# A change to a kernel

A Trainium2 kernel in Tile. Each change is traced through the code before it is run; then its result is given, and at the end why.

## The inputs

From the reference program:

~~~python
D_MODEL = 1024
BATCH = 1
SEQ = 1024
DEPTH = 2
GRID_W = 64
CTX_LEN = 256
N_BRANCH = 4
BRANCH_W = 256
EPS = 1e-6
ROPE_BASE = 10000.0
BLOCK = 128
NEG_INF = -1e30
POOL_WINDOWS = (2, 4, 8, 16)
POOL_GROUP = BRANCH_W // len(POOL_WINDOWS)
MLA_HEADS = 4
MLA_NOPE = 64
MLA_ROPE = 32
MLA_V = 64
MLA_Q_RANK = 192
MLA_KV_RANK = 128
DIFF_HEADS = 4
DIFF_QK = 32
DIFF_V = 2 * DIFF_QK
SWA_HEADS = 4
SWA_KV_HEADS = 2
SWA_HEAD = 64
SWA_WINDOW = 128
SPLITS = (
    ('pool_in', BRANCH_W),
    ('mla_cq', MLA_Q_RANK),
    ('mla_ckv', MLA_KV_RANK),
    ('mla_kr', MLA_ROPE),
    ('diff_q', DIFF_HEADS * 2 * DIFF_QK),
    ('diff_k', DIFF_HEADS * 2 * DIFF_QK),
    ('diff_v', DIFF_HEADS * DIFF_V),
    ('swa_q', SWA_HEADS * SWA_HEAD),
    ('swa_k', SWA_KV_HEADS * SWA_HEAD),
    ('swa_v', SWA_KV_HEADS * SWA_HEAD),
    ('gates', N_BRANCH * BRANCH_W),
    ('merge', N_BRANCH * D_MODEL),
)
IN_COLS = sum(w for _, w in SPLITS)
_drawn_inputs = setup_inputs
def setup_inputs(seed: int = 0) -> dict:
    key = jax.random.key(seed)
    ks = jax.random.split(key, 24)
    L = DEPTH
    def nrm(k, shape, s):
        return jax.random.normal(k, shape, jnp.float32) * s
    return {
        'x': nrm(ks[0], (BATCH, SEQ, D_MODEL), 1.0),
        'c': nrm(ks[1], (BATCH, D_MODEL), 1.0),
        'ctx': nrm(ks[2], (BATCH, CTX_LEN, D_MODEL), 1.0),
        'c_ctx': nrm(ks[3], (D_MODEL,), 1.0),
        'w_mod': nrm(ks[4], (L, D_MODEL, 3 * D_MODEL), 0.5 * D_MODEL ** -0.5),
        'b_mod': nrm(ks[5], (L, 3 * D_MODEL), 0.01),
        'g_pre': 1.0 + nrm(ks[6], (L, D_MODEL), 0.05),
        'g_post': 1.0 + nrm(ks[7], (L, D_MODEL), 0.05),
        'w_in': nrm(ks[8], (L, D_MODEL, IN_COLS), D_MODEL ** -0.5),
        'w_pool': nrm(ks[9], (L, len(POOL_WINDOWS), POOL_GROUP, POOL_GROUP), POOL_GROUP ** -0.5),
        's_pool': 1.0 + nrm(ks[10], (L, BRANCH_W), 0.05),
        'g_cq': 1.0 + nrm(ks[11], (L, MLA_Q_RANK), 0.05),
        'w_uq': nrm(ks[12], (L, MLA_Q_RANK, MLA_HEADS * (MLA_NOPE + MLA_ROPE)), MLA_Q_RANK ** -0.5),
        'g_ckv': 1.0 + nrm(ks[13], (L, MLA_KV_RANK), 0.05),
        'w_uk': nrm(ks[14], (L, MLA_KV_RANK, MLA_HEADS * MLA_NOPE), MLA_KV_RANK ** -0.5),
        'w_uv': nrm(ks[15], (L, MLA_KV_RANK, MLA_HEADS * MLA_V), MLA_KV_RANK ** -0.5),
        'lam_q1': nrm(ks[16], (L, DIFF_QK), 0.1),
        'lam_k1': nrm(ks[17], (L, DIFF_QK), 0.1),
        'lam_q2': nrm(ks[18], (L, DIFF_QK), 0.1),
        'lam_k2': nrm(ks[19], (L, DIFF_QK), 0.1),
        'g_diff': 1.0 + nrm(ks[20], (L, DIFF_V), 0.05),
        'sink': nrm(ks[21], (L, SWA_HEADS), 0.5),
        'w_br': nrm(ks[22], (L, N_BRANCH, BRANCH_W, D_MODEL), BRANCH_W ** -0.5),
        'w_out': nrm(ks[23], (L, D_MODEL, D_MODEL), D_MODEL ** -0.5),
    }
def setup_inputs(seed=0):
    import zlib
    import numpy as np
    out = dict(_drawn_inputs(seed))
    spreads = {}
    factors = {'b_mod': 3.038,
     'g_post': 2.801,
     's_pool': 3.756,
     'g_cq': 8.0,
     'g_ckv': 8.0,
     'lam_q1': 4.642,
     'lam_q2': 5.247,
     'lam_k2': 5.109,
     'g_diff': 4.497,
     'sink': 64.0}
    for name, (base, spread) in spreads.items():
        noise = np.random.default_rng([zlib.crc32(name.encode()), seed]).standard_normal(out[name].shape)
        drawn = base * np.exp(spread * noise) if base else spread * noise
        out[name] = __import__('jax').numpy.asarray(drawn.astype(out[name].dtype))
    for name, factor in factors.items():
        out[name] = (out[name] * factor).astype(out[name].dtype)
    return out
~~~

## The kernel

This version passes the check below. Parts that the changes do not touch are left out, as marked.

~~~python
import math
from contextlib import ExitStack
import concourse.bass as bass
import concourse.tile as tile
from concourse import mybir
from concourse._compat import with_exitstack
F = mybir.dt.float32
R = mybir.dt.float32r
AF = mybir.ActivationFunctionType
ALU = mybir.AluOpType
AX = mybir.AxisListType
DRAM = bass.MemoryType.DRAM
PSUM = bass.MemoryType.PSUM
D = 1024
# ... lines 15 to 17 left out
NT = T // 128
KT = D // 128
EPS = 1e-6
DEPTH = 2
# ... lines 22 to 26 left out
def kernel_body(ctx: ExitStack, tc: tile.TileContext, A: dict, out: bass.AP):
    nc = tc.nc
    def pool(name, bufs, es=ctx, **kw):
        if "space" not in kw:
            kw["reuse_waits"] = "tile"
        return es.enter_context(tc.tile_pool(name=name, bufs=bufs, **kw))
# ... lines 33 to 39 left out
    def act(o, i, func=AF.Copy, **kw):
        return nc.scalar.activation(out=o, in_=i, func=func, **kw)
    def tt(o, a, b, op, e=None):
        return (e or nc.vector).tensor_tensor(out=o, in0=a, in1=b, op=op)
# ... lines 44 to 46 left out
    def ts(o, a, s1, s2=None, op0=ALU.mult, op1=None, e=None):
# ... lines 48 to 54 left out
    def dma(o, i, e=None):
        o, i = (a.bitcast(F) if a.dtype == R else a for a in (o, i))
        (e or nc.sync).dma_start(out=o, in_=i)
# ... lines 58 to 65 left out
    dma(kc, A["consts"])
# ... lines 67 to 90 left out
    mv = dram.tile([4, 128, NT, 128], R, name="mv")
    dqd = dram.tile([8, 2, 32, T], R, name="dqd")
    dkd = dram.tile([2, 8, 32, T], R, name="dkd")
    dvd = dram.tile([4, 128, NT, 128], R, name="dvd")
    sqd = dram.tile([2, 4, 64, T], R, name="sqd")
    skd = dram.tile([2, 2, 64, T], R, name="skd")
    svd = dram.tile([2, 128, NT, 128], R, name="svd")
    rsd = dram.tile([2 * NT, 128], F, name="rsd")
    rdd = dram.tile([4, 4 * NT, 128], F, name="rdd")
    cc = kc[:, 208:224].rearrange("p (k c) -> p k c", c=2)
    cs = const.tile([128, KT, 2], F, name="cs")
    act(cs, cc, AF.Sigmoid)
    tt(cs, cs, cc, ALU.mult)
    class Mod:
        def __init__(self, l):
            self.l = l
            o = 128 + 40 * l
            self.b, self.gpr, self.gpo = kc[:, o:o + 24], kc[:, o + 24:o + 32], kc[:, o + 32:o + 40]
            ts(self.b[:, 8:16], self.b[:, 8:16], 1.0, op0=ALU.add)
            self.ab = const.tile([128, 3, KT, 2], F, name=f"ab{l}")
            self.gt = const.tile([128, 2, KT], F, name=f"gt{l}")
        def put(self, j, v, cols=slice(0, 2)):
            a, k = divmod(j, KT)
            b = self.b[:, j:j + 1]
            if a == 0:
                ts(self.ab[:, 0, k], v, b, op0=ALU.add)
            elif a == 1:
                ts(self.ab[:, 1, k, cols], v, b, self.gpr[:, k:k + 1], ALU.add, ALU.mult)
            else:
                ts(self.gt[:, :, k], v, b, self.gpo[:, k:k + 1], ALU.add, ALU.mult)
    mods = [Mod(l) for l in range(DEPTH)]
    def dot(jk, a, b, start, o):
        nc.vector.tensor_tensor_reduce(out=jk, in0=a, in1=b, scale=1.0, scalar=start, op0=ALU.mult, op1=ALU.add,
                                       accum_out=o)
    class Later:
        def __init__(self):
            self.now = 0.0
            self.gens = []
        def add(self, gen, delay):
            self.gens.append([gen, self.now + delay])
        def tick(self, us):
            self.now += us
            while self.gens and self.gens[0][1] <= self.now:
                g = self.gens[0]
                d = next(g[0], None)
                if d is None:
                    self.gens.pop(0)
                    if self.gens:
                        self.gens[0][1] = max(self.gens[0][1], g[1])
                else:
                    g[1] += d
        def drain(self):
            while self.gens:
                self.tick(1.0)
        def upto(self, done):
            while not done():
                self.tick(1.0)
# ... lines 148 to 190 stand in the diff
        pc = ps_o.tile([128, 512], F, name="acc", tag="acc")[:, 0:nt]
        for i in range(nt):
            nc.tensor.matmul(pc[:, i:i + 1], acc[:, i * 128:(i + 1) * 128], ones[:, 0:1], start=True, stop=True)
        rs = p.tile([128, 4], F, name="crs", tag="crs")[:, 0:nt]
        ts(rs, pc, 1.0 / D, EPS, ALU.mult, ALU.add)
        tt(rs, rs, nhalf[:, 0:nt], ALU.pow, nc.gpsimd)
        return rs
    def square_ones(p):
        o = p.tile([128, 128], F, name="sq1", bufs=1)
        nc.gpsimd.memset(o, 1.0)
        return o
    def spread(rs, n, p, sq1):
        nt = n // 128
        dg = p.tile([128, 4, 128], F, name="dg", tag="dg", bufs=1)
        for i in range(nt):
            ts(dg[:, i], ident, rs[:, i:i + 1])
        rb = ps_t.tile([128, 4, 128], F, name="pt", tag="pt").rearrange("p a b -> p (a b)")
        for i in range(nt):
            nc.tensor.matmul(rb[:, i * 128:(i + 1) * 128], sq1, dg[:, i], start=True, stop=True)
        return rb[:, 0:n]
    def sum_sq(acc, x, k, p, e=None):
        if k == 0:
            act(acc, x, AF.Square)
        else:
            q = p.tile([128, 512], F, name="sq", tag="sq", bufs=3)[:, 0:x.shape[-1]]
            act(q, x, AF.Square)
            tt(acc, acc, q, ALU.add, e)
    class Stream:
        def __init__(self):
            self.p = pool("ws", 2)
            self.cur = {}
        def load(self, key, tiles=None, e=nc.gpsimd, use=None):
            l, i = key
            if use is not None:
                key = key + (use,)
            if key in self.cur:
                return
            m = 96 if i == W_X else 128
            raw = self.p.tile([128, KT, 128], F, name="wraw", tag="wraw")[:, :, 0:m]
            if i >= W_O:
                src = A["w_out"][l, i - W_O]
            else:
                off = l * (54 * WT + 128 * 8 * 96) + i * WT
                src = A["w_in"][off:off + 128 * 8 * m].rearrange("(p k c) -> p k c", p=128, k=KT)
            dma(raw, src)
            wh, wl = tiles or [self.p.tile([128, KT, 128], R, name=n, tag=n) for n in ("wh", "wl")]
            split(raw, wh[:, :, 0:m], wl[:, :, 0:m], e)
            self.cur[key] = (wh, wl, m)
        def group(self, key, ps, c0, n, ks, xh=None, xl=None):
            wh, wl, m = self.cur[key]
            mm3(ps, lambda k: wh[:, k, 0:m], lambda k: wl[:, k, 0:m],
                xh or (lambda k: H(0, k, c0, n)), xl or (lambda k: H(1, k, c0, n)), ks, KT)
        def body(self, key, chunks, evac, keep=False, pre=None):
            m = self.cur[key][2]
            for c0, n in chunks:
                if pre:
                    pre(c0, n)
                ps = dense_ps(n, m)
# ... lines 249 to 255 left out
    class Dense:
        def __init__(self, l):
            self.l = l
            self.items = []
            self.gen = None
            self.owed = 0.0
            self.ticks = []
        def add(self, name, load, body):
            self.items.append((name, load, body))
        def tile(self, st, i, chunks, evac, pre=None):
            self.add(i, lambda: st.load((self.l, i)), lambda: st.body((self.l, i), chunks, evac, pre=pre))
        def step(self):
            while True:
                if self.gen is None:
                    if not self.items:
                        return None
                    name, load, body = self.items.pop(0)
                    if load:
                        load()
                    self.gen = body()
                    nxt = [it for it in self.items if it[1]]
                    if nxt:
                        nxt[0][1]()
                try:
                    c = next(self.gen)
                    for t in self.ticks:
                        t.tick(c)
                    return c
                except StopIteration:
                    self.gen = None
        def fill(self, us):
            self.owed += us
            while self.owed > 0:
                c = self.step()
# ... lines 290 to 293 left out
        def until(self, name):
            while any(it[0] == name for it in self.items):
                self.step()
            while self.gen is not None:
# ... lines 298 to 302 left out
    def startup(es, three, crow):
        p = pool("su", 2, es, side="right")
        sq1 = square_ones(p)
        m0 = mods[0]
        sums = p.tile([128, KT, 2], F, name="sums", bufs=1)
        x0 = h_tile(0, 1, F)
        x1a, x1b = (h_tile(a, 2, F).rearrange("p k n -> p (k n)").rearrange("p (k n) -> p k n", k=4) for a in range(2))
        jk = p.tile([128, D], F, name="jk", bufs=1)
        tiles = [p.tile([128, KT, 128], R, name=f"w2{i}", bufs=1) for i in range(2)]
        x2 = p.tile([128, KT, 256], F, name="x2", bufs=1)
# ... lines 313 to 316 left out
        def fetch(c0, n, ks=range(0, KT, 2)):
            for k in ks:
                x = x0 if c0 == 0 else x2 if c0 == SEQ else (x1a, x1b)[k // 4]
                j = k % 4 if c0 == 512 else k
                dma(x[:, j:j + 2], A["xt"][k:k + 2, :, c0:c0 + n].rearrange("k p n -> p k n"))
# ... lines 322 to 331 left out
        def finish(k, c0, n):
# ... lines 333 to 335 left out
            if c0:
                stt(x, x, a, rbs[c0], ALU.mult, ALU.mult)
# ... lines 338 to 343 left out
        def mod_load(k):
            if k < KT:
                mw[k] = p.tile([128, KT, 128], F, name="wmod", tag="wmod", bufs=3)
                dma(mw[k], A["w_mods"][k])
                wm[k] = p.tile([128, D], F, name="wmr", tag="wmr", bufs=WMB)
                dma(wm[k], A["w_modt"][0, 8 + k])
        rows = {}
        def mod_rows(k):
            if k < KT:
                w = mw.pop(k)
# ... lines 354 to 356 left out
                r = p.tile([2, 128], F, name="mrow", tag="mrow", bufs=1)
                act(r, ps[0:2, 0:128])
                rows[k] = r, ps
        def mod_run(k):
            if k < KT:
                r, ps = rows.pop(k)
                nc.tensor.transpose(ps[:, 256:258], r, ident[0:2, 0:2])
                m0.put(k, ps[:, 256:258])
                scale_dot(k, 0)
        def scale_dot(k, i):
            dot(jk, wm[k], crow[i], 0.0, sums[:, k, i:i + 1])
            m0.put(8 + k, sums[:, k, i:i + 1], slice(i, i + 1))
        fetch(*ALL[0])
        st.load((0, three[0]), None, nc.vector)
        mod_load(0)
        st.load((0, three[1]), None, nc.vector)
        mod_load(1)
        st.load((0, three[2]), tiles, nc.vector)
        mod_load(2)
        def silu_row(c):
            for g in range(2):
                act(crow[c][:, g * 512:g * 512 + 512], spread(cs[:, 4 * g:4 * g + 4, c], 512, p, sq1))
# ... lines 379 to 386 left out
        row = p.tile([128, 512], F, name="rbs", tag="nacc")
        act(row, rbs[0])
        for k in range(KT):
            x = X(k, 0)
            tt(x, x, row, ALU.mult, nc.gpsimd)
# ... lines 392 to 429 left out
    def layer(l, es_prev):
        qch = ALL if l == 0 else LAT
        nq = NT if l == 0 else 8
# ... lines 433 to 436 left out
        negm = {r: sta.tile([128, 4, nq], F, name=f"negm{r}") for r in (1, 2, 3)}
        ssum = {r: sta.tile([128, 4, nq], F, name=f"ssum{r}") for r in (1, 2, 3)}
# ... lines 439 to 457 left out
        def to_rows(src, w, dst, pst):
            nc.tensor.transpose(pst[0:w, 0:128], src, ident)
            rst = sta.tile([4 * NT, 128], F, name="rst", tag="rst")
            nc.vector.tensor_copy(out=rst[0:w], in_=pst[0:w, 0:128])
            dma(dst, rst[0:w])
        def stats(i, c0, n, pss):
# ... lines 464 to 471 left out
            w = NT if i == W_CKV else nq
            if (c0 + n) // 128 == w:
                v = rs[:, o:o + w]
                ts(v, pss[:, o:o + w], 1.0 / (128 if i == W_CKV else 192), EPS, ALU.mult, ALU.add)
                tt(v, v, nhalf[:, 0:w], ALU.pow, nc.gpsimd)
                yield 4.0
                to_rows(v, w, rsd[o:o + w], pss[:, 512 if i == W_CKV else 1024:])
        with ExitStack() as es:
            if l == 0:
                for t, ps in startup(es, three, [z0[:, 0:D], z1[:, 0:D]]):
# ... lines 482 to 503 left out
        def f32(tag, n):
            return p2.tile([128, {"t1": 528, "t2": 528}.get(tag, 512)], F, name=tag, tag=tag, bufs=1 if tag == "tab_S" else 2)[:, 0:n]
        def table(name, c0, n):
            t = f32("tab_" + name[0], n)
            dma(t, A[name][:, c0:c0 + n])
            return t
        def spl(src, dh, dl, scale=None):
            pp = slice(0, src.shape[0])
# ... lines 512 to 517 left out
            else:
                act(hi, src, scale=scale)
                stt(lo, src, scale, hi.bitcast(F), ALU.mult, ALU.subtract)
# ... lines 521 to 529 left out
        def roped(w, dst, chunks, scale, heads, hd, tabs):
            keep = {}
            def ev1(ps, c0, n):
                if c0 == 0:
                    vals.drain()
                    keep[0] = p2.tile([128, T], F, name="zt1", tag="zt1", bufs=1)
                act(keep[0][:, c0:c0 + n], ps, scale=scale)
            dense.tile(st, w, chunks, ev1)
            def ev2(ps, c0, n):
# ... lines 539 to 542 left out
                for half in range(2):
                    t1 = f32("t1", n)
                    t2 = f32("t2", n)
                    tt(t1, (z1_, z2)[half], ct, ALU.mult)
                    tt(t2, (z2, z1_)[half], sb, ALU.mult, nc.gpsimd)
                    tt(t1, t1, t2, (ALU.subtract, ALU.add)[half])
                    hs = slice(half * hd, half * hd + hd)
# ... lines 550 to 554 left out
        def values(w, dst, h0):
            keep = {}
            def ev(ps, c0, n):
                if c0 == 0:
                    vals.drain()
                    keep[0] = p2.tile([128, T], F, name="zt1", tag="zt1", bufs=1)
# ... lines 561 to 578 left out
        def keys_swa():
# ... lines 580 to 586 left out
            def rest(z, zs, tabs, c0, n):
                tt(z, z, tabs[0], ALU.mult)
                tt(zs, zs, tabs[1], ALU.mult, nc.gpsimd)
# ... lines 590 to 599 left out
        def pooled():
            LP = 8 + SEQ + 8 + CTX + 8
            H_, L_ = slice(64, 128), slice(0, 64)
            wph = p2.tile([128, 2, 128], R, name="wph", bufs=1)
            wpl = p2.tile([128, 2, 128], R, name="wpl", bufs=1)
            spc = p2.tile([128, 2], F, name="spc", bufs=1)
# ... lines 606 to 608 left out
            def weights():
                wpr = f32("zc", 256).rearrange("p (a b) -> p a b", a=2)
                nc.gpsimd.memset(wpr, 0.0)
                for g in range(4):
                    o = 64 * (g % 2)
                    dma(wpr[o:o + 64, g // 2, o:o + 64], A["w_pool"][l, g])
                split(wpr, wph, wpl)
                dma(spc, A["s_pool"][l].rearrange("(j p) -> p j", p=128))
            for j in range(2):
                def ev(ps, c0, n, j=j):
                    if c0 == 0:
# ... lines 620 to 622 left out
                        keep[j] = p2.tile([128, LP], F, name="up", tag="zt1", bufs=1)
# ... lines 624 to 626 left out
                def rest(j=j):
                    for c0, n in qch:
# ... lines 629 to 641 left out
                        dma(rc, A["rcnt"][j, :, c0:c0 + n])
                        t1 = f32("tab_S", n)
                        tt(t1, b[:, 8:8 + n], rc, ALU.mult)
# ... lines 645 to 669 left out
        def gcol(name, n0, n):
            t = p1.tile([128, 1], F, name=name + str(n0))
            dma(t[0:n], A[name][l, n0:n0 + n].unsqueeze(1))
            return t[0:n]
        def wsplit(name, r0, rows, cols):
            raw = f32("zc", cols)[0:rows]
            dma(raw, A[name][l, r0:r0 + rows])
            h = p1b.tile([128, cols], R, name=f"{name}{r0}h")[0:rows]
            lo = p1b.tile([128, cols], R, name=f"{name}{r0}l")[0:rows]
# ... lines 679 to 690 left out
        dma(c32, A["Cm"])
        kr = slice(64, 96)
        def key_rope():
            zs, t, sk = (lat_tile(i, F) for i in range(3))
            dma(sk[kr], A["Sk"][kr])
# ... lines 696 to 698 left out
            tt(t[kr], z1[kr], c32[kr], ALU.mult)
            tt(zs[kr], zs[kr], sk[kr], ALU.mult, nc.gpsimd)
# ... lines 701 to 708 left out
        def norm_row(which, c0, n):
            rb = p1b.tile([128, 512], F, name="rb", tag="rb", bufs=NB)[:, 0:n]
            dma(rb, rows_[which:which + 1, c0:c0 + n].broadcast_to([128, n]))
            return rb
        def normed(z, rows, g, rb, c0, n, h, lo):
            f = z[0:rows, c0:c0 + n]
            stt(f, f, g, rb[0:rows], ALU.mult, ALU.mult)
            split(f, h[0:rows, c0:c0 + n], lo[0:rows, c0:c0 + n])
# ... lines 717 to 719 left out
        def put(i, ps, n, dh, dl, scale=None):
            hi, lo = (x[:, 0:n] for x in stage(i))
            if scale is None:
                act(hi, ps)
                tt(lo, ps, hi.bitcast(F), ALU.subtract)
            else:
                act(hi, ps, scale=scale)
                stt(lo, ps, scale, hi.bitcast(F), ALU.mult, ALU.subtract)
            dh(hi)
            dl(lo)
        cnt_ = [0]
        def up_k(c0, n, j):
            cs_, ws = slice(c0, c0 + n), slice(j * 128, (j + 1) * 128)
# ... lines 733 to 736 left out
            put(cnt_[0], ps, n, lambda h: dma(heads_inner(mk[0, 2 * j:2 * j + 2, :, cs_]), h),
                lambda h: dma(heads_inner(mk[1, 2 * j:2 * j + 2, :, cs_]), h))
        def up_v(t0):
            ps = latent_ps(512)
            for i in range(2):
                ks, o = slice((t0 + i) * 128, (t0 + i + 1) * 128), ps[:, i * 256:i * 256 + 256]
# ... lines 743 to 753 left out
        qn = nq * 128
        def up_q(c0, n, j, zq=None):
            cs_, ws = slice(c0, c0 + n), slice(j * 128, (j + 1) * 128)
# ... lines 757 to 759 left out
            if j < 2:
                cnt_[0] += 1
                put(cnt_[0], ps, n, lambda h: dma(heads_inner(mq[0, 2 * j:2 * j + 2, 0:64, cs_]), h),
# ... lines 763 to 765 left out
        def up_all():
# ... lines 767 to 774 left out
            for i, (a, c) in enumerate(todo):
                for z, rows, g, h, lo in [((zkv, 128, gkv, kvh, kvl),), ((z0, 128, gq0, q0h, q0l), (z1, 64, gq1, q1h, q1l))][a]:
                    normed(z, rows, g, rb[i], *c, h, lo)
# ... lines 778 to 786 left out
            dma(sq, A["Sq"][:, 0:qn])
# ... lines 788 to 795 left out
            tt(zq, zq, c32[:, 0:qn], ALU.mult)
            tt(zs, zs, sq, ALU.mult, nc.gpsimd)
# ... lines 798 to 804 left out
            for a, x in enumerate((hi, lo)):
                for hf in range(2):
                    for h in range(4):
                        o = 64 * hf + 16 * h
                        dma(mq[a, h, 64 + 16 * hf:80 + 16 * hf, 0:qn], x[o:o + 16])
# ... lines 810 to 816 left out
        while ups.gens or ahead_.gens:
            dense.step()
# ... lines 819 to 825 left out
        dma(smask, A["smask"])
        lam = f32("t1", 128).rearrange("p (a c) -> p a c", a=4)
        for i, n in enumerate(("lam_q1", "lam_k1", "lam_q2", "lam_k2")):
            dma(lam[:, i], A[n][l:l + 1, :].broadcast_to([128, 32]))
        lt = f32("t2", 64).rearrange("p (a c) -> p a c", a=2)
        lv = lam.rearrange("p (a b) c -> p a b c", b=2)
        tt(lt, lv[:, :, 0], lv[:, :, 1], ALU.mult)
# ... lines 833 to 839 left out
        dma(sink, A["sink"][l:l + 1, :].broadcast_to([128, 4]))
# ... lines 841 to 853 left out
        def prob(nk):
            return kp.tile([128, T], F, name="P", tag="P", bufs=5)[:, 0:nk]
        pend = []
        last = {}
        def behind(ins, other):
            tc.add_manual_dep(ins.ins, other.ins.name, mybir.DependencyInfo(
                mybir.DependencyClass.NoSync, mybir.DependencyReason.DATA), reason="order")
        def pv_steps(Ps, vt, kts, dst):
# ... lines 862 to 877 left out
            def apply(g):
# ... lines 879 to 881 left out
                th, tl = st_.pop(g)
# ... lines 883 to 890 left out
            def step(g):
                if len(pend) == 2:
                    pend.pop(0)()
                turn(g)
                pend.append(lambda: apply(g))
            return [lambda g=g: step(g) for g in range(0, nk, 2)]
# ... lines 897 to 899 left out
        def key_tile():
            return kp.tile([128, T], R, name="kt", tag="kt", bufs=3)
# ... lines 902 to 905 left out
        def q_tile():
            return kp.tile([128, 2, 256], R, name="qt", tag="qt", bufs=2)
        def mla_units():
            for h in range(4):
# ... lines 910 to 915 left out
                for p, ch, kts in pairs:
                    def load(h=h, c0=p * 256):
                        qt = q_tile()
                        dma(qt[0:96], mq[:, h, :, c0:c0 + 256].rearrange("a d n -> d a n"))
                        return qt
                    def run(kv, qt, h=h, p=p, ch=ch, kts=kts):
                        kh, kl, vt = kv
                        Ps = []
                        k0, nk = kts[0] * 128, len(kts) * 128
                        def score(i):
                            ps = scores()
                            qs = slice(i * 128, (i + 1) * 128)
                            for b0, n in ch:
                                o = ps[:, b0 - k0:b0 - k0 + n]
                                ks = slice(b0, b0 + n)
                                nc.tensor.matmul(o, qt[0:96, 0, qs], kh[0:96, ks], start=True, stop=False)
                                nc.tensor.matmul(o, qt[0:96, 0, qs], kl[0:96, ks], start=False, stop=False)
                                nc.tensor.matmul(o, qt[0:96, 1, qs], kh[0:96, ks], start=False, stop=True)
                            P = prob(nk)
                            t = 2 * p + i
                            softmax(ps[:, 0:nk], P, negm[1][:, h, t:t + 1], ssum[1][:, h, t:t + 1])
                            Ps.append(P)
                        return ([lambda: score(0), lambda: score(1)],
                                lambda: pv_steps(Ps, vt, kts, lambda o: dma(yd[1][h, :, p * 256:p * 256 + 256], o)))
                    yield (1, h), keys, load, run
        def diff_units():
            for h in range(4):
# ... lines 943 to 952 left out
                for p, ch, kts in pairs:
                    def load(h=h, c0=p * 256):
                        qt = q_tile()
                        src = dqd[2 * h:2 * h + 2].rearrange("m a d n -> (a d) m n")[:, :, c0:c0 + 256]
                        for rep in range(2):
                            dma(qt[64 * rep:64 * rep + 64], src)
                        return qt
                    def run(kv, qt, h=h, p=p, ch=ch, kts=kts):
                        Ps, Pm = [], {}
                        k0, nk = kts[0] * 128, len(kts) * 128
                        def score(i, mp):
                            qs = slice(i * 128, (i + 1) * 128)
                            t = 2 * p + i
                            s1 = ssum[2][:, h, t:t + 1]
                            ps = scores()
                            for b0, n in ch:
                                last["s"] = nc.tensor.matmul(ps[:, b0 - k0:b0 - k0 + n], qt[:, mp, qs],
                                                             kv[mp][:, b0:b0 + n], start=True, stop=True)
                            P = prob(nk)
                            m_ = kp.tile([128, 1], F, name="m", tag="m")
                            if mp:
                                s2 = kp.tile([128, 2], F, name="s2", tag="s2")
                                softmax(ps[:, 0:nk], P, m_, s2[:, 0:1])
                                Pm[i] = P, s2
                                return
                            softmax(ps[:, 0:nk], P, m_, s1)
                            P2, s2 = Pm.pop(i)
                            r = s2[:, 1:2]
                            nc.vector.reciprocal(out=r, in_=s2[:, 0:1])
                            stt(r, r, nlam, s1, ALU.mult, ALU.mult)
                            if i == 0:
                                ts(P2, P2, r, 1.0, ALU.mult, ALU.mult, nc.gpsimd)
                                tt(P, P, P2, ALU.add, nc.gpsimd)
                            else:
                                stt(P, P2, r, P, ALU.mult, ALU.add)
                            Ps.append(P)
                        return ([lambda i=i, mp=mp: score(i, mp) for i in range(2) for mp in (1, 0)],
                                lambda: pv_steps(Ps, kv[2], kts, lambda o: dma(yd[2][h, :, p * 256:p * 256 + 256], o)))
                    yield (2, h), keys, load, run
        def swa_units():
            for g in range(2):
# ... lines 994 to 1001 left out
                for b in range(nq):
                    def view(qt):
                        return qt.rearrange("p a c -> p (a c)")[:, 0:256].rearrange("p (h c) -> p h c", h=2)
                    def load(g=g, b=b):
                        qt = q_tile()
                        for a in range(2):
                            dma(view(qt)[64 * a:64 * a + 64],
                                sqd[a, 2 * g:2 * g + 2, :, b * 128:b * 128 + 128].rearrange("h d n -> d h n"))
                        return qt
                    def run(kv, qt, g=g, b=b):
                        qv = view(qt)
                        wins = [w for w in (b - 1, b, b + 1) if 0 <= w < 8] if b < 8 else []
                        nk = 256 + 128 * len(wins)
                        segs = [(256, 1024, 256)]
                        if wins:
                            segs.append((512, wins[0] * 128, len(wins) * 128))
                        Ps = []
                        def score(i):
                            ps = scores()
                            for o0, k0, n in segs:
                                for a in range(2):
                                    nc.tensor.matmul(ps[:, o0:o0 + n], qv[:, i, :], kv[a][:, k0:k0 + n],
                                                     start=a == 0, stop=a == 1)
                            P = prob(nk)
                            h = 2 * g + i
                            mask = None
                            if b == 0:
                                mask = smask.rearrange("p (a c) -> p a c", a=2)[:, :, 0:256]
                            elif wins:
                                mask = smask[:, 0:nk]
                            softmax(ps[:, 256:256 + nk], P, negm[3][:, h, b:b + 1], ssum[3][:, h, b:b + 1], mask, h)
                            Ps.append(P)
                        def dst(o):
                            dma(yd[3][2 * g:2 * g + 2, :, b * 128:b * 128 + 128].rearrange("h d n -> d h n"),
                                o.rearrange("p (h n) -> p h n", h=2))
                        return ([lambda: score(0), lambda: score(1)],
                                lambda: pv_steps(Ps, kv[2], [8, 9] + wins, dst))
                    yield (3, g), keys, load, run
        units = [u for f in (diff_units, mla_units, swa_units) for u in f()]
        kvs, qts = {}, {}
        def prefetch(i):
            if i < len(units):
                key, keys, load, _ = units[i]
# ... lines 1045 to 1050 left out
                if i not in qts:
                    qts[i] = load()
        def close_row(r):
            s = ssum[r]
            if r == 3:
                for h in range(4):
                    e = c1.tile([128, nq], F, name="e", tag="e")
# ... lines 1058 to 1060 left out
            to_rows(s.rearrange("p h t -> p (h t)"), 4 * nq, rdd[r, 0:4 * nq], dense_ps(512))
# ... lines 1062 to 1064 left out
        for i, (key, keys, load, run) in enumerate(units):
            mains, after = run(kvs[key], qts.pop(i))
            us, turns = FILL[l][key[0]], TURNS[key[0]]
            f = us / (len(mains) + sum(turns))
            for a, main in enumerate(mains):
# ... lines 1070 to 1074 left out
                while todo and (todo[0][0] < i - 1 or a and n):
                    todo.pop(0)[1]()
# ... lines 1077 to 1083 left out
            dense.fill(1.0)
            g()
        while pend:
            dense.fill(1.0)
            pend.pop(0)()
        dense.until(W_G + 7)
        es_a.close()
        es_p.close()
        es_g = ExitStack()
        es_y, es_r = ExitStack(), ExitStack()
        es_t = ExitStack()
        mp = pool(f"mp{l}", 1, es_g)
        mq_ = pool(f"mq{l}", 1, es_t, side="right")
        ya = pool(f"ya{l}", 2, es_y)
        tp = pool(f"tp{l}", 2, es_y)
        rp = pool(f"rp{l}", 1, es_r, side="right")
        yb = pool(f"yb{l}", 1, es_r, side="right")
        p3s = scores()
        gd = mp.tile([128, 1], F, name="gd")
        dma(gd, A["gdr"][l].unsqueeze(1))
        ts(gd, gd, 1.0 - lam_init)
        mts = [(mp, mq_)[i > 0].tile([128, KT, n], F, name=f"m{i}") for i, (_, n) in enumerate(qch)]
        def M(k, c0, n):
            ci = c0 // 512
            return mts[ci][:, k, c0 - 512 * ci:c0 - 512 * ci + n]
        def tmp(tag, n):
            return tp.tile([128, 512], F, name=tag, tag=tag, bufs=1)[:, 0:n]
        def load_y(r, j, c0, n):
            y = tmp("yb" if r == 0 and c0 == 512 else "ya", n)
            if r == 0:
                dma(y, yd[0][j, :, c0:c0 + n])
                return y, None
            yb = tmp("yb", n)
            dma(y, yd[r][2 * j:2 * j + 2, 0:64, c0:c0 + n].rearrange("h c n -> c h n"))
            dma(yb, yd[r][2 * j:2 * j + 2, 64:128, c0:c0 + n].rearrange("h c n -> c h n"))
            return y, yb
        def join_y(r, y, yb):
            if r:
                late(tt(y, y, yb, ALU.add))
            return y
        def diff_norm():
            acc = p3s[:, 0:4 * nq].rearrange("p (h t) -> p h t", h=4)
            for j in range(2):
                for c0, n in qch:
                    ld = load_y(2, j, c0, n)
                    yield 3.5
                    y = join_y(2, *ld)
                    s = tmp("yb", n)
                    act(s, y, AF.Square)
                    yield 2.5
                    for i in range(n // 128):
                        nc.tensor.matmul(acc[:, 2 * j:2 * j + 2, c0 // 128 + i], s[:, i * 128:(i + 1) * 128], blk,
                                         start=True, stop=True)
            s1 = ssum[2]
            ms = negm[2]
            tt(s1, s1, s1, ALU.mult)
            ts(s1, s1, EPS)
            stt(ms, acc, 1.0 / 64, s1, ALU.mult, ALU.add)
# ... lines 1142 to 1148 stand in the diff
                g = tmp("rb" if r == 0 and c0 == 512 else "g", n)
                dma(g, zgd[2 * r + j, :, c0:c0 + n])
                if r > 0:
                    rb = tmp("rb", n)
                    src = rdd[r, 2 * j * nq:(2 * j + 2) * nq].rearrange("(h t) p -> h (t p)", h=2)[:, c0:c0 + n]
                    dma(rb, src.unsqueeze(0).broadcast_to([64, 2, n]))
                yield GY[0]
                y = join_y(r, *ld)
                sg = tmp("sgy", n)
                late(act(sg, g, AF.Sigmoid))
                tt(g, g, sg, ALU.mult, nc.gpsimd if r else None)
                if r > 0:
                    if r == 2:
                        stt(y, y, gd, rb, ALU.mult, ALU.mult)
                    else:
                        tt(y, y, rb, ALU.mult)
                yield GY[1]
                late(tt(y, y, g, ALU.mult))
                yt = (yb if (2 * r + j) % 3 == 2 else ya).tile([128, 2, n], R, name="yt", tag=f"yt{c0}")
                ygs[r, j, c0] = yt
                act(yt[:, 0], y)
                last["y"] = tt(yt[:, 1], y, yt[:, 0].bitcast(F), ALU.subtract)
                yield GY[2]
        ygs = {}
        wos, m0s = [], []
        def first_m(p):
            t = [p.tile([128, 2, 512], R, name="w", tag="w") for _ in range(4)]
            wos.append(p)
            m0s.append([t[k // 2][:, k % 2] for k in range(KT)])
        def branch_mm(r, d, sg, bh, bl):
            for c0, n in qch:
                if c0 < SEQ:
                    pb = ps_t.tile([128, 4, 128], F, name="pt", tag="pt").rearrange("p a b -> p (a b)")[:, 0:n]
                else:
                    pb = ps_o.tile([128, 512], F, name="acc", tag="acc")[:, 0:n]
                mm3(pb, lambda k: bh[:, k], lambda k: bl[:, k],
                    lambda k: ygs[r, k, c0][:, 0], lambda k: ygs[r, k, c0][:, 1], range(2), 2)
                mv_ = M(d, c0, n)
                s = sg[c0]
                if r == 0:
                    t = tt(mv_, s, pb, ALU.mult)
                else:
                    t = tt(s, s, pb, ALU.mult)
                if c0 == 0 and "y" in last:
                    behind(t, last.pop("y"))
                if r:
                    tt(mv_, mv_, s, ALU.add, nc.gpsimd)
                if r == 3 and c0 == 0:
                    act(m0s[0][d], mv_)
        order = [(r, d) for r in range(4) for d in range(KT)]
        prev = None
        prep = Later()
        prep.add(gated_y(0, 0), 0.0)
# ... lines 1202 to 1208 stand in the diff
                if us is None:
                    return
                prep.tick(us)
        for q, (r, d) in enumerate(order):
            i = W_M + r * 8 + d
            if q + 1 < len(order):
                st.load((l, i + 1))
            else:
                st.load((l, W_O), use=0)
            braw = tp.tile([128, 2, 128], F, name="braw", tag="braw", bufs=1)
            dma(braw, A["w_br"][l, r, d])
            bh = tp.tile([128, 2, 128], R, name="bh", tag="bh")
            bl = tp.tile([128, 2, 128], R, name="bl", tag="bl")
            split(braw, bh, bl)
            sg = {}
            def ev(ps, c0, n, sg=sg):
                if n == 512:
                    sg[c0] = tp.tile([128, 512], F, name="sg", tag="sg", bufs=3)
                else:
                    sg[c0] = tp.tile([128, 256], F, name="sgc", tag="sgc", bufs=1)
                act(sg[c0], ps, AF.Sigmoid)
            if r < 3 and d == 4:
                prep.add(gated_y(r + 1, 0), 0.0)
            if r and d == 0:
                prep.add(gated_y(r, 1), 0.0)
            body = st.body((l, i), qch, ev)
            some(body, KT)
            if prev:
                if prev[1] == 0:
                    prep.drain()
                branch_mm(*prev)
                if prev[:2] == (0, 0):
                    prep.add(diff_norm(), 0.0)
            if (r, d) == (3, 0):
                es_r.close()
                first_m(pool(f"wh{l}", 4, es_t, side="right"))
            for _ in range(3):
                some(body, KT)
                if rm and q > 0:
                    rm.step()
            prev = (r, d, sg, bh, bl)
        branch_mm(*prev)
        es_y.close()
        po = pool(f"po{l}", 2, es_t, side="right")
        cks = ALL if l == 0 else [(0, 512), (512, 256), (768, 256)]
        sq1 = square_ones(po)
        def post(c0, n, acc):
            c = 0 if c0 < SEQ else 1
            ys = [M(k, c0, n) for k in range(KT)]
            xi = {}
            w = 1024 // n
            def fetch(k):
                if k % w == 0 and k < KT:
                    t = po.tile([128, D], F, name="xi", tag="xi", bufs=2 + l).rearrange("p (k n) -> p k n", k=w)[:, :, 0:n]
                    dma(t, (A["xt"] if l == 0 else xmid)[k:k + w, :, c0:c0 + n].rearrange("k p n -> p k n"))
                    for i in range(w):
                        xi[k + i] = t[:, i]
            def store(dst, k):
                if k % 2:
                    dma(dst[k - 1:k + 1, :, c0:c0 + n].rearrange("k p n -> p k n"), M(slice(k - 1, k + 1), c0, n))
# ... lines 1269 to 1276 left out
            for k in range(KT):
# ... lines 1278 to 1280 left out
                stt(y, y, mods[l].gt[:, c, k:k + 1], rb, ALU.mult, ALU.mult)
                x = xi.pop(k)
# ... lines 1283 to 1296 left out
            for k in range(KT):
                y, b = ys[k], mods[l + 1].ab[:, 0, k, c:c + 1]
                hi = H(0, k, c0, n)
                stt(y, y, mods[l + 1].ab[:, 1, k, c:c + 1], rb, ALU.mult, ALU.mult)
# ... lines 1301 to 1307 left out
        steps = [(ci, d) for ci in range(len(cks)) for d in range(KT)]
        stay = l + 1 == DEPTH
        def kept(d):
# ... lines 1311 to 1314 left out
            return [hs[a, ci][:, t * D:(t + 1) * D].rearrange("p (k c) -> p k c", k=KT) for t in (2 * i, 2 * i + 1)]
        hs = {}
        def ahead(q):
            if stay:
                if q < KT:
                    st.load((l, W_O + q), kept(q) if q < KT - 1 else None, nc.vector, q)
            elif q < len(steps):
# ... lines 1322 to 1324 left out
                st.load((l, W_O + steps[q][1]), tiles, nc.vector, q)
            elif l + 1 < DEPTH:
                i = three[q - len(steps)]
                tiles = [wos[0].tile([128, KT, 128], R, name="w", tag="w") for _ in range(2)] if i == W_CQ0 else None
                st.load((l + 1, i), tiles, nc.vector)
        for q in range(1, 3):
            ahead(q)
        for q, (ci, d) in enumerate(steps):
# ... lines 1333 to 1350 left out
            last = q + 1 == len(steps)
# ... lines 1352 to 1372 left out
def _layout(inp):
# ... lines 1374 to 1388 left out
    def run(n, w, s=0):
        return off[n] + s + np.arange(w)
    cols = np.concatenate([run("ckv", 128), run("cq", 128), halves(off["dq"], 8, 32), halves(off["dk"], 8, 32),
                           run("dv", 256), halves(off["sq"], 4, 64), halves(off["sk"], 2, 64), run("sv", 128),
                           run("pool", 256), run("gates", 256), off["gates"] + 256 + inner(6), run("merge", 4096)])
    lastc = np.concatenate([run("cq", 64, 128), run("kr", 32)])
    w = a["w_in"]
    big = w[:, :, cols].reshape(L, 8, 128, 54, 128).transpose(0, 3, 2, 1, 4).reshape(L, -1)
# ... lines 1397 to 1400 left out
    r = {
        "xt": np.concatenate([a["x"][0], a["ctx"][0]], 0).T.reshape(8, 128, T),
        "cr": np.stack([a["c"][0], a["c_ctx"]]),
        "w_modt": a["w_mod"].reshape(L, 1024, 24, 128).transpose(0, 2, 3, 1),
# ... lines 1405 to 1415 left out
    row, col = (t // 64).astype(f4), (t % 64).astype(f4)
    def tab(rot, i):
        nf = rot // 4
        inv = np.exp(f4(-math.log(10000.0)) * np.arange(nf, dtype=f4) / f4(nf)).astype(f4)
        ang = np.concatenate([row[:, None] * inv, col[:, None] * inv], -1).astype(f4)
# ... lines 1421 to 1448 left out
_OUT = (D, SEQ)
def kernel(**inputs):
# ... lines 1451 to 1464 left out
    return _np.asarray(r.results[0]["out_0_dram"]).T.reshape(1, SEQ, D)
~~~

## The check

Each version is built for the chip and then run in the instruction-level simulator with its race detector on. The run must end, and the outputs must be finite and agree with the reference within bounds. A version can fail by a data race, a semaphore race, a deadlock, NaN or inf, wrong values, a read of memory that it has not written, or a refusal by the build. The simulator fills memory that was never written with NaN and refuses most reads of bytes that still belong to an earlier tile. Tile gives a tile its slot at its first write; tiles of one tag take their slots in the order in which the code first writes them, while other ready work may be reordered; a deadlock over slots is found when the kernel is built. The race detector takes semaphore waits and drains, with what follows from them, as order. Queue order serves between TensorE's matmuls and transposes, except in the row-tile case below; on another engine it does not order a compute instruction's write after an earlier compute instruction's read, whatever the distance. It also counts as data races, when nothing orders them, two engines on one PSUM bank and 32-partition quadrant, reads included; two matmuls from different row tiles of one tiling mode into one bank and quadrant; and two Pool instructions in which different Q7 cores both read or both write the same 16 partitions, the cores being counted from each operand's start partition. A wait on an engine's compute instruction covers its earlier compute instructions. Most reads of SBUF or PSUM bytes last written under another tensor's name are refused, padding included.

## Change 1, to the kernel above

~~~diff
--- before.py
+++ after.py
@@ -148,43 +148,40 @@
     ready = set()
     later = Later()
     class RowMods:
-        def __init__(self, js, p, jk):
+        def __init__(self, js, p, jk, slots):
             self.js, self.p, self.jk = js, p, jk
-            self.part = p.tile([128, len(js), 2], F, name="mpart", bufs=1)
             self.sums = p.tile([128, len(js), 2], F, name="msums", bufs=1)
-            self.steps = [(hf, q) for hf in range(2) for q in range(len(js))]
-            self.c = None
+            self.c = p.tile([128, 2, D], F, name="crow", bufs=1)
+            self.slots = slots
+            self.slot = 0
             self.at = 0
             self.w = {}
-        def load(self, n):
-            if n < len(self.steps) and n not in self.w:
-                hf, q = self.steps[n]
+            for i in range(2):
+                dma(self.c[:, i], A["cr"][i:i + 1].broadcast_to([128, D]))
+            for q in range(2):
+                self.load(q)
+        def load(self, q):
+            if q < len(self.js) and q not in self.w:
                 l, j = self.js[q]
-                w = self.p.tile([128, 512], F, name="wmt", tag="wmt", bufs=2)
-                dma(w, A["w_modt"][l, j, :, hf * 512:hf * 512 + 512])
-                self.w[n] = w
-        def row(self, hf):
-            self.c = self.p.tile([128, 2, 512], F, name="crow", tag="crow", bufs=1)
+                self.w[q] = self.p.tile([128, D], F, name="wmt", tag="wmt", bufs=3)
+                dma(self.w[q], A["w_modt"][l, j])
+        def step(self):
+            self.slot += 1
+            while self.at < min(len(self.js), self.slot * len(self.js) // self.slots):
+                self.run()
+        def run(self):
+            q = self.at
+            if q == 0:
+                for i in range(2):
+                    c, e = self.c[:, i], self.jk
+                    act(e, c, AF.Sigmoid)
+                    tt(c, c, e, ALU.mult)
+            self.load(q + 2)
+            w = self.w.pop(q)
             for i in range(2):
-                c, e = self.c[:, i], self.jk
-                dma(c, A["cr"][i:i + 1, hf * 512:hf * 512 + 512].broadcast_to([128, 512]))
-                act(e, c, AF.Sigmoid)
-                tt(c, c, e, ALU.mult)
-        def step(self):
-            if self.at >= len(self.steps):
-                return
-            hf, q = self.steps[self.at]
-            if q == 0:
-                self.row(hf)
-            self.load(self.at)
-            self.load(self.at + 1)
-            w = self.w.pop(self.at)
-            for i in range(2):
-                dot(self.jk, w, self.c[:, i], self.part[:, q, i:i + 1] if hf else 0.0,
-                    (self.sums if hf else self.part)[:, q, i:i + 1])
-            if hf:
-                l, j = self.js[q]
-                mods[l].put(j, self.sums[:, q])
+                dot(self.jk, w, self.c[:, i], 0.0, self.sums[:, q, i:i + 1])
+            l, j = self.js[q]
+            mods[l].put(j, self.sums[:, q])
             self.at += 1
     def col_rs(acc, n, p):
         nt = n // 128
@@ -1142,7 +1139,7 @@
             msf = ms.rearrange("p h t -> p (h t)")
             tt(msf, msf, nhalf[:, 0:4 * nq], ALU.pow, nc.gpsimd)
             yield 9.0
-            to_rows(msf, 4 * nq, rdd[2, 0:4 * nq], p3s[:, 512:1024])
+            to_rows(msf, 4 * nq, rdd[2, 0:4 * nq], p3s[:, 256:512])
         def gated_y(r, j):
             for c0, n in qch:
                 ld = load_y(r, j, c0, n)
@@ -1202,7 +1199,7 @@
         prep.add(gated_y(0, 1), 0.0)
         prep.tick(0.0)
         st.load((l, W_M))
-        rm = RowMods([(0, 16 + q) for q in range(KT)] + [(1, q) for q in range(3 * KT)], rp, p3s[:, 1024:1536]) if l == 0 else None
+        rm = RowMods([(0, 16 + q) for q in range(KT)] + [(1, q) for q in range(3 * KT)], rp, p3s[:, 512:1536], 66) if l == 0 else None
         def some(body, n):
             for _ in range(n):
                 us = next(body, None)
~~~

### Trace

**1. The diff, hunk by hunk.**
- `RowMods` fields: `part` goes. `crow` becomes `[128, 2, D]`, `wmt` becomes `[128, D]` with `bufs=3`, and `msums` stays. The crow DMAs and loads 0 and 1 move into `__init__`.
- `RowMods.step`/`run`: 32 full-width runs, paced by `slots`, replace 64 half-width steps.
- `diff_norm`: the transpose target moves from `p3s[:, 512:1024]` (bank 1) to `p3s[:, 256:512]` (bank 0).
- Constructor call: `jk` becomes `p3s[:, 512:1536]` (banks 1 and 2), `slots=66`, in pool `rp`.

**2. Are all rows finished before `rp` closes?**
The js list has 8 + 24 = 32 entries. `rm.step()` runs three times for each q > 0, and `es_r.close()` stands at (3, 0), q = 24, before that trip's steps. Calls by the end of q = 23 number 69.
- Slots 1 and 2 give 32//66 = 0 and 64//66 = 0.
- Slot 3 gives 96//66 = 1, so run 0 happens there.
- Slot 33 gives 16, the middle.
- Slot 66 gives 32, at the last call of q = 22.

Later calls find `self.at` at 32 and `min(len(self.js), ...)` at 32, so they touch nothing. No access comes after the close.

**3. Rotation of `wmt`.**
Init writes tiles 0 and 1. Run 0 writes tile 2 and then reads 0. Run 1 writes tile 3 into slot 0, whose two dots were issued in run 0. Run 15 writes tile 17 in place of 14, already read. Runs 30 and 31 load nothing because of `q < len(self.js)`. No slot is requested before its last reader is in the program, so there is no slot cycle.

**4. Shapes and sources.**
`w_modt` is `reshape(L, 1024, 24, 128).transpose(0, 2, 3, 1)`, so `[l, j]` is [128, 1024] and matches `wmt`. `cr` is [2, 1024], and `[i:i + 1].broadcast_to([128, D])` matches `self.c[:, i]`. Both crow rows are written by DMA in init, and run 0 applies the silu before any dot. `msums[:, q, i:i+1]` is written by the accumulator before `put` reads it. With a seed of 0.0 over the full width, `part` is not needed. The values are the same sums.

**5. Operands.**
`act(e, c, AF.Sigmoid)` writes fp32 to PSUM, which is a legal 4-byte write. `tt(c, c, e)` has one PSUM input. The dot reads two SBUF tensors at partition 0 and writes PSUM. The output spans two banks, but the one-bank bound in the Trainium skill's PSUM page is stated for a matmul output. ScalarE and VectorE walk 4 KiB in the partition here. Its advanced details speak of multi-bank reads only and not of writes; that leaves a small doubt.

**6. Does the transpose in bank 0 harm `acc`?**
`acc` is `p3s[:, 0:4 * nq]`, columns 0 to 39 at nq = 10. The transpose fills rows 0 to 39, columns 256 to 383, disjoint. Its `first_mm` effect clears bits only, and each acc matmul is already `start=True, stop=True`. `stt(ms, acc, ...)` precedes the pow, and the transpose reads `msf`, so the VectorE read of bank 0 is over by data dependence. The copy out follows the transpose by dependence. In layer 1, nq = 8 gives 32 columns, with the same result.

**7. Does `jk` meet the transpose or `acc`?**
It now uses banks 1 and 2, and the transpose has left bank 1. ScalarE and VectorE writes of `jk` are in one tensor, which Tile serializes by bank. No conflict remains. Banks 1 and 2 previously held scores under earlier tiles of the tag, and only writes, or reads after `act`, occur here.

**8. Can `rp` hold the tiles?**
Growth per partition:
- Old: part 256 + msums 256 + wmt 2 × 2048 + crow 4096 = 8704 B.
- New: msums 256 + wmt 3 × 4096 + crow 8192 = 20736 B.

That is 12032 B more, so the total deserves forming at the branch stage of layer 0.

**9. What is live beside `rp` in layer 0.**
- Activations H, hi and lo, 8 × 1280 × 4 each: 81920. The chunk views in `startup` (`h_tile(a, 2, F)` reshaped to 4 × 512) agree with this size, and `st.group` still reads both.
- `ws`: wraw, wh, wl at 4096, two of each: 24576.
- `mp` m0: 16384. `mq_` m1 and m2: 16384 + 8192 = 24576.
- `ya`: (4096 + 4096 + 2048) × 2 = 20480. `yb`: 10240.
- `tp`: ya, yb, rb, g, sgy 10240; braw 1024; bh and bl 4096; sg 6144; sgc 1024. Sum 22528.

Total without `rp`: 81920 + 24576 + 16384 + 24576 + 20480 + 10240 + 22528 = 200704 B.

**10. Against the limit.**
The Trainium skill's SBUF page gives 224 KiB active and about 208 KiB usable after the DMA scratch; count with about 212,800 B.
- Old: 200704 + 8704 = 209408, leaving about 3,400.
- The small tiles seen are kc (226 columns, 904; its first 128 columns probably carry ident), ab 384, gt 128, cs 64, nhalf about 160, negm and ssum 960, rst 512, gd 32, and ones at a few dozen. These come to about 3.2 KB, so the passing version fits with a few hundred bytes to spare.
- New: 200704 + 20736 = 221440, already about 8,600 B over that limit before any constant.

**11. Could any of these be dead or shared at that point?**
`es_a` and `es_p` are closed before, so no attention space is counted. `es_t`, `es_y`, `es_g` and `es_r` are open together: `es_r.close()` comes only at q = 24, `es_y.close()` after the last branch. `M` is written from r = 0 on, with all three chunks. `yb` and `ya` are both used from (1, 0). Left and right sides share one partition, so both sides count. The H allocation line and any setting of the scratch size are left out; without a scratch carveout, 224 KiB would hold the roughly 220 KiB needed. The earlier total landing just below 208 KiB speaks for the usual limit.

**12. Weighing.**
Pacing, rotation, shapes, banks and the transpose all close. The one place that does not is the growth of `rp` by 11.75 KiB in a stage that had under 1 KiB free. The shortage would be met when the kernel is built, before any simulation. The forecast is a build refusal for lack of SBUF space, the doubt lying in the unseen allocation limit.

Verdict before the run: the build refuses it (chance of passing: 14 in 100).

### Result

The version was refused by the build.

~~~text
ValueError: Not enough space for pool "rp0" with 20.25 kb per partition, max_allocated=0 in MemoryType.SB. There was 18.6875 kb per partition left
  Pool allocated at kernel.py:32
  line 1460, in kernel: kernel_body(tc, args, o)
~~~

## Trying a fix

Steps 8 and 12 found this fault: their 20736 B is the message's 20.25 kb for `rp0`, against 18.6875 kb left. That remainder likely must still hold `yb`'s 10 KiB, so `rp` may use 8.6875. The wide weight rows can borrow the equally large `wraw` slots.

~~~diff
--- before.py
+++ after.py
@@ -150,5 +150,5 @@
     class RowMods:
         def __init__(self, js, p, jk, slots):
-            self.js, self.p, self.jk = js, p, jk
+            self.js, (p, self.p), self.jk = js, p, jk
             self.sums = p.tile([128, len(js), 2], F, name="msums", bufs=1)
             self.c = p.tile([128, 2, D], F, name="crow", bufs=1)
@@ -159,10 +159,8 @@
             for i in range(2):
                 dma(self.c[:, i], A["cr"][i:i + 1].broadcast_to([128, D]))
-            for q in range(2):
-                self.load(q)
         def load(self, q):
             if q < len(self.js) and q not in self.w:
                 l, j = self.js[q]
-                self.w[q] = self.p.tile([128, D], F, name="wmt", tag="wmt", bufs=3)
+                self.w[q] = self.p.tile([128, D], F, name="wmt", tag="wraw")
                 dma(self.w[q], A["w_modt"][l, j])
         def step(self):
@@ -177,5 +175,5 @@
                     act(e, c, AF.Sigmoid)
                     tt(c, c, e, ALU.mult)
-            self.load(q + 2)
+            self.load(q)
             w = self.w.pop(q)
             for i in range(2):
@@ -1200,5 +1198,5 @@
         prep.tick(0.0)
         st.load((l, W_M))
-        rm = RowMods([(0, 16 + q) for q in range(KT)] + [(1, q) for q in range(3 * KT)], rp, p3s[:, 512:1536], 66) if l == 0 else None
+        rm = RowMods([(0, 16 + q) for q in range(KT)] + [(1, q) for q in range(3 * KT)], (rp, st.p), p3s[:, 512:1536], 66) if l == 0 else None
         def some(body, n):
             for _ in range(n):
~~~

`rp` falls to 8192 + 256 = 8448 B, 8.25 KiB; with 10 KiB for `yb` that is 18.25 of 18.6875. `ws` does not grow, since `wraw` is already 4096 B. Each row is loaded and read within one `run`, and each `wraw` is split within its `load`, so no slot waits for later code. Remaining risks are a pool sum that rests on the order of allocation, and the two-bank `jk`, which the build refusal kept from being run. Chance of passing: 87 in 100.

The patched version passed the check.

The pass confirms that `rp` at 8448 B fits, and that a `jk` over two PSUM banks is accepted in the simulator; it was not run on a chip. That `yb` was still to be placed stays likely, not shown. The patch cures the fault: the 12288 B of `wmt` are no longer asked for. Full-width rows and pacing stay. The load two rows ahead is given up, and the rows now share two slots with `wraw`. No other printed place needs mending.

## Why change 1 failed

The deciding rule comes from the message: a pool must fit in what is left of a partition when the pools open beside it are counted. The Trainium skill's SBUF page supplies the figure of about 208 KiB usable.

Before the change, half-width `wmt` and `crow` tiles held `rp` to 8704 B; if `yb` is placed after `rp`, just 192 B were then free.

On a chip. The build refuses this version, so no program exists and nothing reaches a chip.

The trace in hindsight. The forecast was right, and for the right cause; steps 8 to 10 decided it. Without `rp` and `yb` the trace's list is 190464 B; about 212,800 − 190464 − 19136 leaves about 3,200 B for small tiles, against the 3.2 KB estimated.

The result agrees with step 11's usual limit, the 16 KiB scratch taken off. The H size and the small constants in steps 9 and 10 rested on left-out lines or estimates. Step 5's doubt is settled for the simulator: the patched version keeps `jk` as `p3s[:, 512:1536]`, with writes over two banks, and it passed. The pacing, the full-width sums and the transpose in bank 0 ran in it too. The rotation of step 3 did not, since the patched version loads each row in the run that reads it.

To carry over. When a change widens tiles or adds buffers in a pool opened late in a stage, sum that pool in bytes and add it to every pool open beside it, on both sides and including those opened just after, against about 208 KiB per partition.
